# A change to a kernel

A Trainium2 kernel in Tile. Each change is traced through the code before it is run; then its result is given, and at the end why.

## The inputs

From the reference program:

~~~python
D_MODEL = 1024
BATCH = 1
SEQ = 1024
DEPTH = 2
CTX_LEN = 256
GRID_W = 64
N_EVEN = (DEPTH + 1) // 2
N_ODD = DEPTH // 2
NORM_EPS = 1e-6
F32 = jnp.float32
LRU_WIDTH = D_MODEL
LRU_HEADS = 8
LRU_HEAD_DIM = LRU_WIDTH // LRU_HEADS
LRU_CONV = 4
LRU_C = 8.0
S5_WIDTH = D_MODEL // 2
S5_GROUP = 16
S5_GROUPS = S5_WIDTH // S5_GROUP
S5_STATE = 64
S5_DT_MIN = 1e-3
S5_DT_MAX = 1e-1
EVEN_SPLITS = (LRU_WIDTH, 2 * LRU_WIDTH, 2 * LRU_WIDTH + S5_WIDTH)
EVEN_IN = 2 * LRU_WIDTH + 2 * S5_WIDTH
EVEN_MIX = LRU_WIDTH + S5_WIDTH
MLA_HEADS = 8
MLA_Q_RANK = 384
MLA_KV_RANK = 256
MLA_NOPE = 128
MLA_ROPE = 64
MLA_V = 128
MLA_WIDTH = MLA_HEADS * MLA_V
MLA_SPLITS = (MLA_Q_RANK, MLA_Q_RANK + MLA_KV_RANK, MLA_Q_RANK + MLA_KV_RANK + MLA_ROPE)
MLA_IN = MLA_Q_RANK + MLA_KV_RANK + MLA_ROPE + MLA_WIDTH
MLA_SCALE = 1.0 / math.sqrt(MLA_NOPE + MLA_ROPE)
ROPE_AXIS = MLA_ROPE // 2
ROPE_BASE = 10000.0
Q_BLOCK = 128
kernel_name = 'hybrid_rglru_s5_mla_prefix_dit'
~~~

The reference program's inputs, by name, type and shape:

~~~text
x: float32 [1, 1024, 1024]
c: float32 [1, 1024]
ctx: float32 [1, 256, 1024]
c_ctx: float32 [1024]
norm_g: float32 [2, 1024]
mod_w: float32 [2, 1024, 3072]
mod_b: float32 [2, 3072]
ev_w_in: float32 [1, 1024, 3072]
lru_conv_w: float32 [1, 4, 1024]
lru_conv_b: float32 [1, 1024]
lru_wr: float32 [1, 2, 8, 128, 128]
lru_br: float32 [1, 2, 1024]
lru_wi: float32 [1, 2, 8, 128, 128]
lru_bi: float32 [1, 2, 1024]
lru_lam: float32 [1, 2, 1024]
s5_lam_re: float32 [1, 2, 32, 64]
s5_lam_im: float32 [1, 2, 32, 64]
s5_log_dt: float32 [1, 2, 32, 64]
s5_b_re: float32 [1, 2, 32, 64, 16]
s5_b_im: float32 [1, 2, 32, 64, 16]
s5_c_re: float32 [1, 2, 32, 16, 64]
s5_c_im: float32 [1, 2, 32, 16, 64]
s5_d: float32 [1, 32, 16]
s5_glu_w: float32 [1, 512, 512]
s5_glu_b: float32 [1, 512]
ev_w_out: float32 [1, 1536, 1024]
mla_w_in: float32 [1, 1024, 1728]
mla_q_norm: float32 [1, 384]
mla_w_uq: float32 [1, 384, 1536]
mla_kv_norm: float32 [1, 256]
mla_w_ukv: float32 [1, 256, 2048]
mla_w_out: float32 [1, 1024, 1024]
final_g: float32 [1024]
~~~

## The kernel

This version passes the check below. Parts that the changes do not touch are left out, as marked.

~~~python
import math
from contextlib import ExitStack
import numpy as np
import concourse.bass as bass
import concourse.tile as tile
from concourse import mybir
F32 = mybir.dt.float32
F32R = mybir.dt.float32r
AF = mybir.ActivationFunctionType
ALU = mybir.AluOpType
PSUM = bass.MemoryType.PSUM
DRAM = bass.MemoryType.DRAM
NCTX, NLAT, NT = 256, 1024, 1280
BLK = ((0, 256), (256, 512), (768, 512))
SEG = ((0, 256, 1), (256, 1024, 0))
CH, NCH = 8, 160
EXT = NCH + 32
# ... lines 18 to 24 left out
EPS = 1e-6
SCALE = 1.0 / math.sqrt(192.0)
def shape_constants():
    ident = np.eye(128, dtype=np.float32)
# ... lines 29 to 35 left out
    kpow = np.stack([ang, mag], 1).astype(np.float32)
    c = np.arange(NCH)[None, :]
    tau = np.where(d == 0, c, np.where(c < 32, 31 - c, 191 - c)).astype(np.float32)
    e = np.arange(EXT)[None, :]
    mask = np.where(d == 0, e != 0, e != EXT - 1).astype(np.float32)
    dmask = np.zeros((4, 2, 16, 16), np.float32)
    dmask[:, 0] = np.eye(16)
    inv = np.float32(10000.0) ** (-np.arange(0, 32, 2, dtype=np.float32) / np.float32(32))
    t = np.arange(NLAT)
    row = (t // 64).astype(np.float32)[:, None] * inv
    col = (t % 64).astype(np.float32)[:, None] * inv
    cosr, sinr = [], []
    for a in (row, col):
        cosr += [np.cos(a).T, np.cos(a).T]
        sinr += [-np.sin(a).T, np.sin(a).T]
# ... lines 51 to 57 stand in the diff
def lay_out(x, c, ctx, c_ctx, norm_g, mod_w, mod_b, ev_w_in, lru_conv_w, lru_conv_b, lru_wr, lru_br,
            lru_wi, lru_bi, lru_lam, s5_lam_re, s5_lam_im, s5_log_dt, s5_b_re, s5_b_im, s5_c_re, s5_c_im,
            s5_d, s5_glu_w, s5_glu_b, ev_w_out, mla_w_in, mla_q_norm, mla_w_uq, mla_kv_norm, mla_w_ukv,
            mla_w_out, final_g):
    def chan(a):
        return a.reshape(*a.shape[:-1], -1, 128)
    def wtiles(w, n=128):
        k, m = w.shape
# ... lines 66 to 77 left out
    out["w_in"] = wtiles(ev_w_in[0])
# ... lines 79 to 104 left out
class Kernel:
    def __init__(self, ctx, tc, t):
        self.tc, self.nc, self.t = tc, tc.nc, t
# ... lines 108 to 116 stand in the diff
    def big(self, shape=(128, NT), dtype=F32, name="b"):
        self.n += 1
        return self.slots.tile(list(shape), dtype, name=f"{name}_{self.n}", tag="big", bufs=self.nslots)
# ... lines 120 to 127 stand in the diff
        hi = pool.tile(shape, F32R, name=f"{tag}_hi_{self.n}", tag=tag + "h", bufs=bufs)
        nc.scalar.copy(hi, raw)
        lo = pool.tile(shape, F32R, name=f"{tag}_lo_{self.n}", tag=tag + "l", bufs=bufs)
        nc.vector.tensor_sub(lo, raw, hi.bitcast(F32))
        return hi, lo
    def weights(self, src, k, n=128):
        nc = self.nc
        self.n += 1
        raw = self.wp.tile([128, k, n], F32, name=f"wraw_{self.n}", tag="wraw", bufs=2)
        nc.sync.dma_start(raw, src)
        return self.split(raw, self.wp, "w", 2, [128, k, n])
    def mm3(self, out, w, x, start, stop):
        mm = self.nc.tensor.matmul
        mm(out, w[0], x[0], start=start, stop=False)
        mm(out, w[0], x[1], start=False, stop=False)
        mm(out, w[1], x[0], start=False, stop=stop)
    def load_const(self):
        nc, t = self.nc, self.t
        def ld(name):
            a = self.const.tile(list(t[name].shape), F32, name=f"c_{name}", tag=f"c_{name}")
# ... lines 148 to 156 stand in the diff
        self.ones = c.tile([128, 128], F32, name="ones")
        nc.vector.memset(self.ones, 1.0)
        self.eps = c.tile([128, 1], F32, name="eps")
        nc.vector.memset(self.eps, EPS)
        self.half_pi = c.tile([128, 1], F32, name="half_pi")
        nc.vector.memset(self.half_pi, math.pi / 2)
# ... lines 163 to 198 stand in the diff
        LR, LI, LD = self.s5p[:, 0], self.s5p[:, 1], self.s5p[:, 2]
        sm = sp.tile([128, 12, 32], F32, name="s5small")
        dt, lr, th, n_, u, den, nr, fr, fi, x1, x2 = (sm[:, i] for i in range(11))
        self.s5_rho = c.tile([128, 32], F32, name="s5rho")
        self.s5_u8 = c.tile([128, 32], F32, name="s5u8")
        nc.scalar.activation(dt, LD, AF.Exp)
        tt(lr, LR, dt, ALU.mult)
        tt(th, LI, dt, ALU.mult)
        ts(n_, th, INV_2PI, MAGIC, ALU.mult, ALU.add)
        ts(n_, n_, -MAGIC, None, ALU.add)
        stt(u, n_, -C1, th, ALU.mult, ALU.add)
        stt(u, n_, -C2, u, ALU.mult, ALU.add)
# ... lines 211 to 220 stand in the diff
        nc.vector.tensor_copy(self.s5_u8, v[:, :, 18])
        sn = sp.tile([128, 32, NP], F32, name="s5sin")
        hs = sp.tile([128, 32, NP], F32, name="s5half")
        nc.scalar.activation(sn, v, AF.Sin, scale=TWO_PI)
        nc.scalar.activation(hs, v, AF.Sin, scale=ONE_PI)
        tt(hs, hs, hs, ALU.mult)
        ts(hs, hs, -2.0, 1.0, ALU.mult, ALU.add)
        tt(w, bc(lr, NP), kk(1), ALU.mult)
        nc.scalar.activation(w, w, AF.Exp)
# ... lines 230 to 253 left out
        tmp = sp.tile([128, 2, 32, 16], F32, name="s5tmp", tag="pad", bufs=2)
# ... lines 255 to 272 left out
        p4 = lambda a: a.unsqueeze(3).to_broadcast([128, 8, a.shape[2], 16])
        for ch in range(4):
            g0 = 8 * ch
            gs = slice(g0, g0 + 8)
            for k in range(2):
                V = self.big([128, 8, 8, 16], name="s5V")
                x = self.big([128, 8, 8, 16], name="s5x")
                pr, pi = p4(Pre[:, gs, 0:8]), p4(Pim[:, gs, 0:8])
                tt(V, pr, b4(bb[:, k, gs], 8), ALU.mult)
# ... lines 282 to 288 stand in the diff
                    nc.scalar.copy(st, pt)
                    b0 = (g0 + 4 * q) // 2
                    nc.gpsimd.dma_start(scr[b0:b0 + 2, :, k].rearrange("b p g n -> p b g n"),
                                        st.rearrange("p (b g) n -> p b g n", b=2))
            Cs = []
            for k in range(2):
                C = self.big([128, 8, 9, 16], name="s5C")
                x = self.big([128, 8, 9, 16], name="s5x")
                pr, pi = p4(Pre[:, gs, 8:17]), p4(Pim[:, gs, 8:17])
                tt(C, pr, b4(ccp[:, k, gs], 9), ALU.mult)
                tt(x, pi, b4(ccp[:, 1 - k, gs], 9), ALU.mult)
                if k == 0:
                    tt(C, C, x, ALU.subtract)
                else:
                    stt(C, C, -1.0, x, ALU.mult, ALU.subtract)
                for b in range(4):
                    nc.gpsimd.dma_start(scr[g0 // 2 + b, :, 2 + k],
# ... lines 306 to 312 stand in the diff
                    for k in range(2):
                        C = Cs[k][:, 4 * q + g4].rearrange("p m h -> p (m h)")
                        nc.tensor.matmul(o[:, 16:144], pads[k][:, g], C[:, 16:144], start=(k == 0), stop=(k == 1))
# ... lines 316 to 319 left out
                nc.scalar.copy(Kt[:, Q], pk)
                stt(Kt[:, Q, 0:16], self.dmask, self.s5d[:, Q:Q + 1], Kt[:, Q, 0:16], ALU.mult, ALU.add)
        dst = scr[:, :, 4].rearrange("(q b) p g n -> p q b g n", b=2)
        for j in range(8):
            for g4 in range(4):
                d = dst[16 * j:16 * j + 16, :, g4 // 2, g4 % 2]
                nc.gpsimd.dma_start(d[:, :, 16 * j:128], Kt[32 * g4:32 * g4 + 16, :, 0:(8 - j) * 16])
                if j:
# ... lines 328 to 380 stand in the diff
        nc.scalar.activation(e, e, AF.Exp, scale=-1.0)
        ts(s, e, 2.0, None, ALU.add)
        nc.vector.reciprocal(s, s)
        tt(s, s, e, ALU.mult)
        tt(s2, s, s, ALU.mult)
        ts(q, s2, 1.0 / 17, 1.0 / 15, ALU.mult, ALU.add)
        for k in (13, 11, 9, 7, 5, 3, 1):
            tt(q, q, s2, ALU.mult)
            ts(q, q, 1.0 / k, None, ALU.add)
# ... lines 390 to 392 left out
        self.lru_s = self.const.tile([128, 2, 8, 2], F32, name="lrus")
        ts(self.lru_s[:, 0], q, -8.0, None, ALU.mult)
        ts(self.lru_s[:, 1], q, 4.0, None, ALU.mult)
    def head_in(self, h):
        nc = self.nc
        x = self.big([128, NT], name="xa")
        u = self.big([128, NT], name="u")
        cw = lambda k: self.lru[:, h, k:k + 1]
# ... lines 401 to 429 stand in the diff
                for s, z in BLK:
                    p = self.bank([128, z], "g", 3)
                    self.mm3(p, (gw[0][:, q], gw[1][:, q]), tuple(a[:, s:s + z] for a in us), True, True)
                    k = 7 + 2 * d + q
                    nc.scalar.activation(o[:, s:s + z], p, AF.Sigmoid, bias=self.lru[:, h, k:k + 1])
            ri.append((r, i))
        ab = []
        for d in range(2):
            r, i = ri[d]
            a = self.big([128, NT], name="a")
            nc.scalar.activation(a, r, AF.Exp, scale=self.lru_s[:, 0, h, d:d + 1])
            nc.scalar.activation(r, r, AF.Tanh, scale=self.lru_s[:, 1, h, d:d + 1])
            ab.append(a)
        for d in range(2):
            nc.scalar.activation(ri[d][0], ri[d][0], AF.Sqrt)
        hs = []
        for d in range(2):
            (r, i), a = ri[d], ab[d]
            nc.vector.tensor_mul(i, i, u)
            stt(i, a, 1.0, i, ALU.add, ALU.mult)
            nc.vector.tensor_mul(i, i, r)
            if d == 0:
                scan(r, a, i, 0.0, ALU.mult, ALU.add)
            else:
                rv = lambda v, s, z: v[:, s:s + z][:, ::-1]
# ... lines 455 to 462 stand in the diff
        tt, ts, scan = nc.vector.tensor_tensor, nc.vector.tensor_scalar, nc.vector.tensor_tensor_scan
        def tl(shape, tag, bufs=1):
            return sp.tile(shape, F32, name=f"{tag}_{b}", tag=tag, bufs=bufs)
        w = tl([128, 5, 2, 128], "s5wt", 2)
        nc.sync.dma_start(w, self.s5scr[b])
        U = tl([128, 2, NCH], "U", 2)
        for g in range(2):
            c0 = (2 * b + g) * 16
# ... lines 471 to 482 left out
        nc.scalar.activation(cos, cos, AF.Sin, scale=-TWO_PI, bias=self.half_pi)
        rho = tl([128, 2, 2, EXT], "rho")
        for g in range(2):
            nc.scalar.activation(rho[:, :, g], self.mask.unsqueeze(1).to_broadcast([128, 2, EXT]), AF.Copy,
                                 scale=self.s5_rho[:, 2 * b + g:2 * b + g + 1])
# ... lines 488 to 512 left out
        tt(R, R, t2, ALU.add)
        p = self.bank([128, 2, NCH], "s5", 2)
# ... lines 515 to 518 left out
        y = tl([128, 2, NCH], "y")
        nc.scalar.copy(y, p)
# ... lines 521 to 549 stand in the diff
                p = self.bank([128, z], "g", 3)
                for kt in range(4):
                    self.mm3(p, (w[0][:, kt], w[1][:, kt]), (ys[kt][1][:, s:s + z], ys[kt][2][:, s:s + z]), kt == 0, kt == 3)
# ... lines 553 to 560 stand in the diff
        nc.scalar.copy(hi, m)
        lo = alloc([128, width], F32R, name="lo")
        nc.vector.tensor_sub(lo, m, hi.bitcast(F32))
# ... lines 564 to 615 stand in the diff
            nc.sync.dma_start(xr, self.t["xT"][dt])
            for (s, z), i in zip(BLK, (1, 0, 0)):
                p = self.bank([128, z], "mm", 3)
# ... lines 619 to 625 stand in the diff
            else:
# ... lines 627 to 639 stand in the diff
        for dt in range(8):
            al = self.big if dt < 3 else self.far
            hi = al([128, NT + 2], F32R, name="n1hi")
            lo = al([128, NT + 2], F32R, name="n1lo")
# ... lines 644 to 655 stand in the diff
    def proj1(self, nt, lat):
        nc = self.nc
        w = self.weights(self.t["mla_in"][nt], 8)
        n = NLAT if lat else NT
        o = self.big([128, n], name="pr")
        bias = self.wp.tile([128, 2], F32, name=f"bias{nt}", tag="bias", bufs=4)
        off = NCTX if lat else 0
        if lat:
            blocks = [(256 + 342 * i, 342) for i in range(3)]
        else:
            blocks = [(0, 258), (258, 512), (770, 512)]
        for s, z in blocks:
# ... lines 668 to 670 left out
            if s <= 256 < s + z:
                nc.vector.tensor_copy(bias, p[:, 256 - s:258 - s])
            for a, b in ((s, min(s + z, 256)), (max(s, 258), s + z)):
                if a < b:
                    t0 = a - (2 if a >= 258 else 0)
                    nc.vector.tensor_mul(o[:, t0 - off:t0 - off + b - a], p[:, a - s:b - s], self.rstd1[:, t0:t0 + b - a])
        return o, bias
    def low_rank(self, nts, lat, g0):
# ... lines 679 to 703 stand in the diff
        nc.vector.stream_shuffle(sw, src[:, s:s + NLAT], [(i + 16) % 32 for i in range(32)])
        nc.vector.tensor_mul(sw, sw, self.rope_t[1])
        nc.vector.tensor_mul(dst[:, s:s + NLAT], src[:, s:s + NLAT], self.rope_t[0])
        nc.vector.tensor_add(dst[:, s:s + NLAT], dst[:, s:s + NLAT], sw)
# ... lines 708 to 718 stand in the diff
            nc.vector.tensor_scalar(kr[:, s:s + z], kr[:, s:s + z], bias[:, i:i + 1], None, ALU.add)
        self.rope(kr, kr, NCTX)
        self.kr = self.split_big(kr)
        self.ckv = self.low_rank((1, 2), False, 27)
        self.cq = self.low_rank((3, 4, 5), True, 24)
        for h in range(8):
            g, bias = self.proj1(6 + h, True)
            nc.scalar.activation(g, g, AF.Silu, bias=bias[:, 1:2])
            nc.gpsimd.dma_start(self.gdr[h], g)
        self.queries()
    def make_q(self, nt):
        w = self.weights(self.t["w_uq"][nt], 3)
        for s in (0, 512):
            p = self.bank([128, 512], "mm", 3)
            for kt in range(3):
                self.mm3(p, (w[0][:, kt], w[1][:, kt]), tuple(a[:, s:s + 512] for a in self.cq[kt]), kt == 0, kt == 2)
            yield slice(s, s + 512), p
    def queries(self):
# ... lines 737 to 742 stand in the diff
                nc.scalar.copy(q[:, e], p)
            self.rope(q, q, 0)
            hi, lo = self.split_big(q, NLAT)
            for r in range(2):
                d = self.qrdr[2 * pr + r]
                own, other = slice(64 * r, 64 * r + 64), slice(64 - 64 * r, 128 - 64 * r)
                nc.gpsimd.dma_start(d[own], hi[own])
                nc.gpsimd.dma_start(d[other], lo[own])
# ... lines 751 to 757 left out
    def load_q(self, h):
# ... lines 759 to 765 left out
        sg = self.big([128, NLAT], name="sgl")
# ... lines 767 to 792 left out
    def attention(self):
        nc = self.nc
        self.rslots.release()
        self.at = self.pool("at", "right")
        self.odr = self.dram.tile([8, 128, NLAT], F32, name="odr")
        units = [(h, p) for h in range(8) for p in range(NLAT // 256)]
        st = {}
        mm = nc.tensor.matmul
        def products(u, e, d, s, z):
            h, p_ = u
            k, q, qr, _, _ = st[h]
            hb = 64 * (h % 2)
            c0 = 256 * p_ + 128 * e
# ... lines 806 to 811 left out
        class Rows:
# ... lines 813 to 816 left out
            def lat(r, n):
# ... lines 818 to 861 left out
        def finish(u, pv):
            h, p_ = u
            _, _, _, sg, o = st[h]
            cs = slice(256 * p_, 256 * p_ + 256)
# ... lines 866 to 868 left out
        with self.tc.manual_schedule():
# ... lines 870 to 878 left out
            kk, fs = self.make_k(0)
# ... lines 880 to 882 left out
            prev = None
            for n in range(len(units) + 1):
                u = units[n] if n < len(units) else None
                if u and u[0] < 7:
                    h, nxt = u[0] + 1, u[0] // 2 + 1
                    if u[1] == 0:
                        nq = self.load_q(h)
                        nk, fs = self.make_k(h)
# ... lines 891 to 958 left out
                if u:
                    prev = (u, (r0, r1), late_)
        self.at.release()
    def out1(self):
        nc = self.nc
        self.rslots = self.pool("D", "right")
        os = []
        for h in range(8):
            o = self.big([128, NLAT], name="o")
# ... lines 968 to 997 stand in the diff
def program(tc, t, upto=None):
# ... lines 999 to 1005 stand in the diff
    import concourse.bacc as bacc
    from concourse.bass_utils import run_bass_kernel_spmd
    arrays = lay_out(**{k: np.asarray(v) for k, v in inputs.items()})
    nc = bacc.Bacc("TRN2", target_bir_lowering=False, num_devices=1)
    t = {k: nc.dram_tensor(f"in_{k}", a.shape, F32, kind="ExternalInput").ap() for k, a in arrays.items()}
    t["out"] = nc.dram_tensor("out_xT", (8, 128, NLAT), F32, kind="ExternalOutput").ap()
# ... lines 1012 to 1015 left out
~~~

## The check

Each version is built for the chip and then run in the instruction-level simulator with its race detector on. The run must end, and the outputs must be finite and agree with the reference within bounds. A version can fail by a data race, a semaphore race, a deadlock, NaN or inf, wrong values, a read of memory that it has not written, or a refusal by the build. The simulator fills memory that was never written with NaN and refuses most reads of bytes that still belong to an earlier tile. Tile gives a tile its slot at its first write; tiles of one tag take their slots in the order in which the code first writes them, while other ready work may be reordered; a deadlock over slots is found when the kernel is built.

## Change 1, to the kernel above

~~~diff
--- before.py
+++ after.py
@@ -51,7 +51,7 @@
     cosr, sinr = np.concatenate(cosr, 0), np.concatenate(sinr, 0)
     rope = np.stack([np.concatenate([cosr, cosr], 0), np.concatenate([sinr, sinr], 0)], 1)
     return {
-        "ident": ident, "kpow": kpow, "tau": tau, "mask": mask,
+        "ident": ident, "sel": np.tile(np.eye(32, 2, dtype=np.float32), (4, 1)), "kpow": kpow, "tau": tau, "mask": mask,
         "dmask": dmask.reshape(128, 16), "rope": rope.astype(np.float32),
     }
 ROPE_ORDER = np.concatenate([np.arange(0, 16), np.arange(32, 48), np.arange(16, 32), np.arange(48, 64)])
@@ -108,9 +108,8 @@
         self.const = ctx.enter_context(tc.tile_pool(name="const", bufs=1))
         self.dram = ctx.enter_context(tc.tile_pool(name="dram", bufs=1, space=DRAM))
         self.n = 0
-    def pool(self, name, side="left", space=None):
-        kw = {"space": space} if space else {"side": side}
-        return self.tc.alloc_tile_pool(name=name, bufs=1, **kw)
+    def pool(self, name, side="left"):
+        return self.tc.alloc_tile_pool(name=name, bufs=1, side=side, reuse_waits="tile")
     def tl(self, pool, shape, tag, bufs, dtype=F32):
         self.n += 1
         return pool.tile(shape, dtype, name=f"{tag}_{self.n}", tag=tag, bufs=bufs)
@@ -120,8 +119,16 @@
     def far(self, shape=(128, NT), dtype=F32, name="f"):
         self.n += 1
         return self.rslots.tile(list(shape), dtype, name=f"{name}_{self.n}", tag="far", bufs=16)
+    def bslot(self, shape=(128, NT), dtype=F32, name="s"):
+        self.n += 1
+        return self.bp.tile(list(shape), dtype, name=f"{name}_{self.n}", tag="b", bufs=7)
     def bank(self, shape, tag, bufs):
-        return self.tl(self.ps, shape, tag, bufs)
+        n = math.prod(shape[1:])
+        p = self.tl(self.ps, [128, 512], tag, bufs)[:, 0:n]
+        if len(shape) == 2:
+            return p
+        names = "abc"[:len(shape) - 1]
+        return p.rearrange(f"p ({' '.join(names)}) -> p {' '.join(names)}", **dict(zip(names, shape[1:])))
     def split(self, raw, pool, tag, bufs, shape):
         nc = self.nc
         self.n += 1
@@ -148,9 +155,9 @@
             nc.sync.dma_start(a, t[name])
             return a
         self.cT = ld("cT")
-        self.mod_b, self.gains = ld("mod_b"), ld("gains")
         self.s5p = ld("s5p")
-        self.kpow, self.tau, self.mask = ld("kpow"), ld("tau"), ld("mask")
+        self.tau, self.mask = ld("tau"), ld("mask")
+        self.sel, self.mod_b, self.gains = ld("sel"), ld("mod_b"), ld("gains")
         self.ident = ld("ident")
         self.lru, self.dmask, self.s5d = ld("lru"), ld("dmask"), ld("s5d")
         c = self.const
@@ -163,36 +170,67 @@
         self.cs = c.tile([128, 8, 32], F32, name="cs")
         nc.vector.memset(self.cs, 0.0)
         nc.scalar.activation(self.cs[:, :, 0:2], self.cT, AF.Silu)
-    def modulate(self, parts, out):
+        self.gneg = c.tile([128, 29], F32, name="gneg")
+        nc.vector.tensor_scalar(self.gneg, self.gains[:, 0:29], -1.0, None, ALU.mult)
+        self.mod = {}
+        for layer, part in ((0, 0), (0, 1), (0, 2), (1, 0), (1, 1), (1, 2)):
+            self.mod[layer, part] = c.tile([128, 2, 8], F32, name=f"mod{layer}{part}")
+    def mod_load(self, runs, alloc):
         nc, t = self.nc, self.t
-        pm = self.bank([128, 512], "s5", 2)
+        tiles = []
+        for j in range(4):
+            m = alloc([128, 2, 512], name="mw")
+            c0 = 0
+            for layer, part, k0, nk in runs:
+                a = part * 1024 + 128 * k0
+                nc.sync.dma_start(m[:, :, c0:c0 + 128 * nk],
+                                  t["mod_w"][layer, 256 * j:256 * j + 256, a:a + 128 * nk].rearrange("(a p) c -> p a c", a=2))
+                c0 += 128 * nk
+            tiles.append(m)
+        return tiles
+    def mod_unit(self, runs, tiles, alloc, tag="s5", bufs=2):
+        nc = self.nc
+        pm = self.bank([128, 512], tag, bufs)
         for kt in range(8):
-            for q, (layer, part) in enumerate(parts):
-                mw = self.big([128, 1024], name="mw")
-                nc.sync.dma_start(mw, t["mod_w"][layer, kt * 128:(kt + 1) * 128, part * 1024:(part + 1) * 1024])
-                for s in range(2):
-                    b = 2 * q + s
-                    nc.tensor.matmul(pm[32 * b:32 * b + 32, :], self.cs[:, kt, :], mw[:, s * 512:(s + 1) * 512],
-                                     start=(kt == 0), stop=(kt == 7))
-        row = self.big([128, 512], name="mrow")
+            g = 32 * (kt % 4)
+            nc.tensor.matmul(pm[g:g + 32, :], self.cs[:, kt, :], tiles[kt // 2][:, kt % 2], start=(kt < 4), stop=(kt >= 4))
+        row = alloc([128, 512], name="mrow")
         nc.vector.tensor_copy(row, pm)
-        pt = self.bank([128, 4, 4, 32], "s5", 2)
+        pt = self.bank([128, 4, 2], tag, bufs)
         for cc in range(4):
-            nc.tensor.transpose(pt[:, cc].rearrange("p b i -> p (b i)"), row[:, cc * 128:(cc + 1) * 128], self.ident)
-        for q, (layer, part) in enumerate(parts):
-            bias = self.mod_b[:, layer, part].rearrange("p (b cc) -> p cc b", b=2)
+            nc.tensor.matmul(pt[:, cc], row[:, 128 * cc:128 * cc + 128], self.sel, start=True, stop=True)
+        c0 = 0
+        for layer, part, k0, nk in runs:
             for i in range(2):
-                nc.vector.tensor_add(out[q][:, i].rearrange("p (b cc) -> p cc b", b=2),
-                                     pt[:, :, 2 * q:2 * q + 2, i], bias)
-    def norm_scale(self, mod_sc, layer):
-        g = self.gains[:, 8 * layer:8 * layer + 8]
+                nc.vector.tensor_add(self.mod[layer, part][:, i, k0:k0 + nk], pt[:, c0:c0 + nk, i],
+                                     self.mod_b[:, layer, part, k0:k0 + nk])
+            c0 += nk
+    def norm_scale(self, layer, k0, nk):
+        sc = self.mod[layer, 1]
+        g = self.gneg[:, 8 * layer + k0:8 * layer + k0 + nk]
         for i in range(2):
-            self.nc.vector.scalar_tensor_tensor(mod_sc[:, i], mod_sc[:, i], 1.0, g, ALU.add, ALU.mult)
-    def rstd_from(self, banks, out, n, off=0):
-        nc = self.nc
+            self.nc.vector.scalar_tensor_tensor(sc[:, i, k0:k0 + nk], sc[:, i, k0:k0 + nk], 1.0, g, ALU.add, ALU.mult)
+    def neg_rstd(self, banks, tmp, n):
+        nc = self.nc
+        r, t, u = tmp
         for ps, s, z in banks:
-            nc.scalar.activation(out[:, s:s + z], ps[:, 0:z], AF.Sqrt, bias=self.eps, scale=1.0 / n)
-        nc.vector.reciprocal(out, out)
+            e = slice(s, s + z)
+            nc.scalar.activation(r[:, e], ps, AF.Ln, bias=self.eps, scale=1.0 / n)
+        for ps, s, z in banks:
+            e = slice(s, s + z)
+            nc.scalar.activation(r[:, e], r[:, e], AF.Exp, scale=-0.5)
+            nc.scalar.activation(t[:, e], r[:, e], AF.Square, scale=math.sqrt(0.5 / n))
+            nc.vector.scalar_tensor_tensor(u[:, e], ps, n * EPS, t[:, e], ALU.add, ALU.mult)
+            nc.vector.scalar_tensor_tensor(u[:, e], u[:, e], -1.5, r[:, e], ALU.add, ALU.mult)
+        return u
+    def column_sums(self, acc, n=NT, tag="g", bufs=3):
+        blocks = BLK if n == NT else [(s, min(512, n - s)) for s in range(0, n, 512)]
+        banks = []
+        for s, z in blocks:
+            p = self.bank([128, z], tag, bufs)
+            self.nc.tensor.matmul(p, self.ones, acc[:, s:s + z], start=True, stop=True)
+            banks.append((p, s, z))
+        return banks
     def s5_setup(self):
         nc, t, c, sp = self.nc, self.t, self.const, self.sp
         tt, ts, stt = nc.vector.tensor_tensor, nc.vector.tensor_scalar, nc.vector.scalar_tensor_tensor
@@ -211,10 +249,12 @@
         stt(u, n_, -C3, u, ALU.mult, ALU.add)
         ts(u, u, INV_2PI, None, ALU.mult)
         NP = 19
-        v = sp.tile([128, 32, NP], F32, name="s5v")
-        w = sp.tile([128, 32, NP], F32, name="s5w")
+        v = sp.tile([128, 32, NP], F32, name="s5v", tag="st", bufs=2)
+        w = sp.tile([128, 32, NP], F32, name="s5w", tag="st", bufs=2)
         bc = lambda a, k: a.unsqueeze(2).to_broadcast([128, 32, k])
-        kk = lambda i: self.kpow[:, i].unsqueeze(1).to_broadcast([128, 32, NP])
+        kpow = sp.tile([128, 2, NP], F32, name="s5k")
+        nc.sync.dma_start(kpow, t["kpow"])
+        kk = lambda i: kpow[:, i].unsqueeze(1).to_broadcast([128, 32, NP])
         tt(v, bc(u, NP), kk(0), ALU.mult)
         ts(w, v, MAGIC, -MAGIC, ALU.add, ALU.add)
         tt(v, v, w, ALU.subtract)
@@ -282,7 +322,7 @@
                 tt(x, pi, b4(bb[:, 1 - k, gs], 8), ALU.mult)
                 tt(V, V, x, ALU.subtract if k == 0 else ALU.add)
                 for q in range(2):
-                    pt = self.bank([128, 4, 128], "mm", 3)
+                    pt = self.bank([128, 4, 128], "s5", 2)
                     for g in range(4):
                         nc.tensor.transpose(pt[:, g], V[:, 4 * q + g].rearrange("p j h -> p (j h)"), self.ident)
                     st = sp.tile([128, 4, 128], F32, name=f"s5st{ch}{k}{q}", tag="st", bufs=2)
@@ -306,7 +346,7 @@
                                         C[:, 2 * b:2 * b + 2, 1:9].rearrange("p g m h -> p g (m h)"))
                 Cs.append(C)
             for q in range(2):
-                pk = self.bank([128, 144], "g", 3)
+                pk = self.bank([128, 144], "s5", 2)
                 for g4 in range(4):
                     g = g0 + 4 * q + g4
                     o = pk[32 * g4:32 * g4 + 32]
@@ -328,53 +368,78 @@
                     nc.gpsimd.dma_start(d[:, :, 0:16 * j], Kt[32 * g4 + 16:32 * g4 + 32, :, (9 - j) * 16:144])
     def norm0(self):
         nc, t = self.nc, self.t
-        self.sh0 = self.const.tile([128, 2, 8], F32, name="sh0")
-        self.sc0 = self.const.tile([128, 2, 8], F32, name="sc0")
         xt = []
         for kt in range(8):
             x = self.big([128, NT], name="xT")
             nc.sync.dma_start(x, t["xT"][kt])
             xt.append(x)
-        self.modulate(((0, 0), (0, 1)), (self.sh0, self.sc0))
-        self.norm_scale(self.sc0, 0)
-        st = [self.bank([128, z], "g", 3) for _, z in BLK]
-        for kt in range(8):
+        runs = [((0, 0, 2 * u, 2), (0, 1, 2 * u, 2)) for u in range(4)]
+        mw = [self.mod_load(r, self.far) for r in runs]
+        acc = self.big([128, NT], name="acc0")
+        nc.scalar.activation(acc, xt[0], AF.Square)
+        for kt in range(1, 8):
             sq = self.big([128, NT], name="sq")
             nc.scalar.activation(sq, xt[kt], AF.Square)
-            for (s, z), p in zip(BLK, st):
-                nc.tensor.matmul(p, self.ones, sq[:, s:s + z], start=(kt == 0), stop=(kt == 7))
-        rstd = self.big([128, NT], name="rstd0")
-        self.rstd_from([(p, s, z) for (s, z), p in zip(BLK, st)], rstd, 1024)
+            nc.vector.tensor_add(acc, acc, sq)
+        banks = self.column_sums(acc)
+        rstd = self.neg_rstd(banks, [self.big(name="rs0") for _ in range(3)], 1024)
         self.n0 = []
-        for kt in range(8):
-            x = xt[kt]
-            hi = self.far(dtype=F32R, name="n0hi")
-            lo = self.far(dtype=F32R, name="n0lo")
-            for s, z, i in SEG:
-                e = slice(s, s + z)
-                nc.vector.scalar_tensor_tensor(x[:, e], x[:, e], self.sc0[:, i, kt:kt + 1], rstd[:, e], ALU.mult, ALU.mult)
-                sh = self.sh0[:, i, kt:kt + 1]
-                nc.scalar.activation(hi[:, e], x[:, e], AF.Identity, bias=sh)
-                nc.vector.scalar_tensor_tensor(lo[:, e], x[:, e], sh, hi.bitcast(F32)[:, e], ALU.add, ALU.subtract)
-            self.n0.append((hi, lo))
-    def w_in(self, nt, evac, tag="mm"):
-        w = self.weights(self.t["w_in"][nt], 8)
-        for s, z in BLK:
-            p = self.bank([128, z], tag, 3)
+        sh, sc = self.mod[0, 0], self.mod[0, 1]
+        for u in range(4):
+            self.mod_unit(runs[u], mw[u], self.row)
+            self.norm_scale(0, 2 * u, 2)
+            for kt in (2 * u, 2 * u + 1):
+                x = xt[kt]
+                hi = self.far(dtype=F32R, name="n0hi")
+                lo = self.far(dtype=F32R, name="n0lo")
+                for s, z, i in SEG:
+                    e = slice(s, s + z)
+                    nc.vector.scalar_tensor_tensor(x[:, e], x[:, e], sc[:, i, kt:kt + 1], rstd[:, e], ALU.mult, ALU.mult)
+                    b = sh[:, i, kt:kt + 1]
+                    nc.scalar.activation(hi[:, e], x[:, e], AF.Identity, bias=b)
+                    nc.vector.scalar_tensor_tensor(lo[:, e], x[:, e], b, hi.bitcast(F32)[:, e], ALU.add, ALU.subtract)
+                self.n0.append((hi, lo))
+    def row(self, shape, name):
+        return self.tl(self.const, shape, name, 1)
+    def w_in(self, nts, evacs):
+        ws = [self.weights(self.t["w_in"][nt], 8) for nt in nts]
+        ps = [[self.bank([128, z], tag, 3) for _, z in BLK] for tag, _ in zip(("mm", "g"), nts)]
+        def part(w, p, b, kt):
+            s, z = BLK[b]
+            self.mm3(p[b], (w[0][:, kt], w[1][:, kt]), tuple(a[:, s:s + z] for a in self.n0[kt]), kt == 0, kt == 7)
+        if len(nts) == 1:
+            for b in range(3):
+                for kt in range(8):
+                    part(ws[0], ps[0], b, kt)
+        else:
             for kt in range(8):
-                self.mm3(p, (w[0][:, kt], w[1][:, kt]), tuple(a[:, s:s + z] for a in self.n0[kt]), kt == 0, kt == 7)
-            evac(p, s, z)
-    def ub(self, i):
-        nc = self.nc
-        u = self.big([128, CH, NCH], name="uT")
-        def evac(p, s, z):
-            nc.scalar.copy(u[:, :, s // CH:(s + z) // CH], p.rearrange("p (c j) -> p j c", j=CH))
-        self.w_in(16 + i, evac, "mm" if i % 2 == 0 else "g")
-        nc.gpsimd.dma_start(self.udr[128 * i:128 * i + 128], u)
+                for w, p in zip(ws, ps):
+                    for b in range(3):
+                        part(w, p, b, kt)
+        for evac, p in zip(evacs, ps):
+            for b, (s, z) in enumerate(BLK):
+                evac(p[b], s, z)
+    def raw_in(self, nts, outs, chunked):
+        nc = self.nc
+        evacs, tiles = [], []
+        for _ in nts:
+            if chunked:
+                o = self.big([128, CH, NCH], name="raw")
+                def evac(p, s, z, o=o):
+                    nc.scalar.copy(o[:, :, s // CH:(s + z) // CH], p.rearrange("p (c j) -> p j c", j=CH))
+            else:
+                o = self.big([128, NT], name="raw")
+                def evac(p, s, z, o=o):
+                    nc.scalar.copy(o[:, s:s + z], p)
+            evacs.append(evac)
+            tiles.append(o)
+        self.w_in(nts, evacs)
+        for o, d in zip(tiles, outs):
+            nc.gpsimd.dma_start(d, o)
     def lru_prep(self):
         nc = self.nc
         lam = self.lru[:, :, 5:7]
-        sp = self.const.tile([128, 4, 8, 2], F32, name="lrusp")
+        sp = self.big([128, 4, 8, 2], name="lrusp")
         e, s, s2, q = (sp[:, i] for i in range(4))
         tt, ts, stt = nc.vector.tensor_tensor, nc.vector.tensor_scalar, nc.vector.scalar_tensor_tensor
         nc.scalar.activation(e, lam, AF.Abs)
@@ -401,29 +466,21 @@
         def evac(p, s, z):
             nc.scalar.copy(x[:, s:s + z], p)
             nc.scalar.activation(u[:, s:s + z], p, AF.Identity, bias=cw(4), scale=cw(2))
-        self.w_in(h, evac)
+        self.w_in((h,), (evac,))
         stt = nc.vector.scalar_tensor_tensor
         for s, z, _ in SEG:
             for k, d in ((0, -2), (1, -1), (3, 1)):
                 a, b = s + max(0, -d), s + z - max(0, d)
                 stt(u[:, a:b], x[:, a + d:b + d], cw(k), u[:, a:b], ALU.mult, ALU.add)
-        uh = self.big([128, NT], F32R, name="uh")
-        nc.scalar.copy(uh, u)
-        ul = self.big([128, NT], F32R, name="ul")
-        nc.vector.tensor_sub(ul, u, uh.bitcast(F32))
-        sg = self.big([128, NT], name="sg")
-        def evac_g(p, s, z):
-            nc.scalar.activation(sg[:, s:s + z], p, AF.Silu)
-        self.w_in(8 + h, evac_g)
-        return u, (uh, ul), sg
-    def head_mix(self, h, u, us, sg):
+        return u, self.split_big(u)
+    def head_mix(self, h, u, us):
         nc = self.nc
         stt, scan = nc.vector.scalar_tensor_tensor, nc.vector.tensor_tensor_scan
         ri = []
         for d in range(2):
-            raw = self.tl(self.sp, [128, 2, 128], "gwraw", 3)
+            raw = self.tl(self.gp, [128, 2, 128], "gwraw", 2)
             nc.sync.dma_start(raw, self.t["gate_w"][h, :, 2 * d:2 * d + 2])
-            gw = self.split(raw, self.sp, "gw", 3, [128, 2, 128])
+            gw = self.split(raw, self.gp, "gw", 2, [128, 2, 128])
             r = self.big([128, NT], name="r")
             i = self.big([128, NT], name="i")
             for q, o in ((0, r), (1, i)):
@@ -455,8 +512,7 @@
                 scan(rv(r, 0, NCTX), rv(a, 0, NCTX), rv(i, 0, NCTX), 0.0, ALU.mult, ALU.add)
                 scan(rv(r, NCTX, NLAT), rv(a, NCTX, NLAT), rv(i, NCTX, NLAT), r[:, 0:1], ALU.mult, ALU.add)
             hs.append(r)
-        nc.vector.tensor_add(hs[0], hs[0], hs[1])
-        nc.vector.tensor_mul(hs[0], hs[0], sg)
+        nc.gpsimd.tensor_add(hs[0], hs[0], hs[1])
         nc.gpsimd.dma_start(self.mixdr[h], hs[0])
     def s5_batch(self, b):
         nc, sp = self.nc, self.sp
@@ -521,29 +577,18 @@
         for g in range(2):
             c0 = (2 * b + g) * 16
             nc.gpsimd.dma_start(self.ydr[c0:c0 + 16].rearrange("h j c -> j h c"), y[:, g])
-    def s5_gate(self):
-        nc = self.nc
-        sgb = []
-        for i in range(4):
-            s_ = self.big([128, CH, NCH], name="sgb")
-            def evac(p, s, z, s_=s_):
-                nc.scalar.activation(s_[:, :, s // CH:(s + z) // CH], p.rearrange("p (c j) -> p j c", j=CH), AF.Silu)
-            self.w_in(20 + i, evac)
-            sgb.append(s_)
-        return sgb
-    def s5_out(self, sgb):
+    def s5_out(self):
         nc = self.nc
         ys = []
         for i in range(4):
-            y = self.big([128, NT], name="yg")
+            y = self.far([128, NT], name="yg")
             nc.sync.dma_start(y, self.ydr[128 * i:128 * i + 128].rearrange("p j c -> p (j c)"))
             nc.scalar.activation(y, y, AF.Gelu_apprx_tanh)
-            yh = self.big([128, NT], F32R, name="yh")
-            nc.scalar.copy(yh, y)
-            yl = self.big([128, NT], F32R, name="yl")
-            nc.vector.tensor_sub(yl, y, yh.bitcast(F32))
-            ys.append((y, yh, yl))
+            ys.append((y, *self.split_big(y, alloc=self.far)))
         for i in range(4):
+            gb = self.big([128, CH, NCH], name="gb")
+            nc.sync.dma_start(gb, self.gbdr[128 * i:128 * i + 128])
+            nc.scalar.activation(gb, gb, AF.Silu)
             w = self.weights(self.t["glu_w"][i], 4)
             g = self.big([128, NT], name="glu")
             for s, z in BLK:
@@ -553,8 +598,16 @@
                 nc.scalar.activation(g[:, s:s + z], p, AF.Sigmoid, bias=self.gains[:, 29 + i:30 + i])
             nc.vector.tensor_mul(g, g, ys[i][0])
             m = self.big([128, NT], name="mixb")
-            nc.vector.tensor_mul(m.rearrange("p (c j) -> p j c", j=CH), g.rearrange("p (j c) -> p j c", j=CH), sgb[i])
-            self.mix[8 + i] = self.split_big(m)
+            nc.vector.tensor_mul(m.rearrange("p (c j) -> p j c", j=CH), g.rearrange("p (j c) -> p j c", j=CH), gb)
+            self.mix[8 + i] = self.split_big(m, alloc=self.bslot if i < 3 else self.big)
+    def mix_a(self, h):
+        nc = self.nc
+        m, g = self.big(name="mixa"), self.big(name="ga")
+        nc.sync.dma_start(m, self.mixdr[h])
+        nc.sync.dma_start(g, self.gadr[h])
+        nc.scalar.activation(g, g, AF.Silu)
+        nc.vector.tensor_mul(m, m, g)
+        self.mix[h] = self.split_big(m, alloc=self.big if h in (2, 3) else self.far)
     def split_big(self, m, width=NT, alloc=None):
         nc, alloc = self.nc, alloc or self.big
         hi = alloc([128, width], F32R, name="hi")
@@ -564,52 +617,55 @@
         return hi, lo
     def layer0(self):
         nc, tc = self.nc, self.tc
-        self.udr = self.dram.tile([512, CH, NCH], F32, name="udr")
-        self.ydr = self.dram.tile([512, CH, NCH], F32, name="ydr")
-        self.mixdr = self.dram.tile([8, 128, NT], F32, name="mixdr")
-        self.x1dr = self.dram.tile([8, 128, NT], F32, name="x1dr")
+        dr = lambda name, shape: self.dram.tile(shape, F32, name=name)
+        self.udr, self.ydr, self.gbdr = (dr(n, [512, CH, NCH]) for n in ("udr", "ydr", "gbdr"))
+        self.mixdr, self.gadr, self.x1dr = (dr(n, [8, 128, NT]) for n in ("mixdr", "gadr", "x1dr"))
         self.slots, self.nslots = self.pool("L"), 11
         self.wp = self.pool("wp", "right")
         self.rslots = self.pool("n0", "right")
         self.norm0()
+        self.gp = self.pool("gw")
+        self.sp = self.pool("setup")
+        urows = lambda d, i: d[128 * i:128 * i + 128]
+        self.raw_in((16, 17), [urows(self.udr, i) for i in (0, 1)], True)
         self.lru_prep()
-        self.sp = self.pool("setup")
+        heads = {0: self.head_in(0)}
         self.s5_setup()
+        self.raw_in((18, 19), [urows(self.udr, i) for i in (2, 3)], True)
         self.sp.release()
         self.sp = self.pool("sp")
-        for i in range(4):
-            self.ub(i)
-        prev = None
         for h in range(8):
-            cur = self.head_in(h)
-            if prev is not None:
-                self.head_mix(h - 1, *prev)
+            if h < 7:
+                heads[h + 1] = self.head_in(h + 1)
+            self.head_mix(h, *heads.pop(h))
             self.s5_batch(2 * h)
             self.s5_batch(2 * h + 1)
-            prev = cur
-        self.head_mix(7, *prev)
+            if h == 0:
+                gate = [((0, 2, 4 * u, 4),) for u in range(2)]
+                for r in gate:
+                    self.mod_unit(r, self.mod_load(r, self.big), self.row)
+        for i in range(4):
+            self.raw_in((20 + i,), [urows(self.gbdr, i)], True)
+        for h in range(8):
+            self.raw_in((8 + h,), [self.gadr[h]], False)
         self.sp.release()
+        self.gp.release()
+        self.bp = self.pool("B")
+        self.mix = [None] * 12
+        self.s5_out()
+        for h in range(8):
+            self.mix_a(h)
+        self.out0()
+        self.bp.release()
         self.slots.release()
-        self.slots, self.nslots = self.pool("B"), 19
-        self.mix = [None] * 12
-        sgb = self.s5_gate()
-        self.rslots.release()
-        self.rslots = self.pool("C", "right")
-        self.s5_out(sgb)
-        for h in range(8):
-            m = self.big(name="mixa")
-            nc.sync.dma_start(m, self.mixdr[h])
-            self.mix[h] = self.split_big(m, alloc=self.far)
-        k = self.const
-        self.gt0, self.sh1, self.sc1, self.gt1 = (k.tile([128, 2, 8], F32, name=n) for n in ("gt0", "sh1", "sc1", "gt1"))
-        self.modulate(((0, 2), (1, 0)), (self.gt0, self.sh1))
-        self.modulate(((1, 1), (1, 2)), (self.sc1, self.gt1))
-        self.norm_scale(self.sc1, 1)
-        self.out0()
+        self.slots, self.nslots = self.pool("B1"), 19
+        self.rstd1 = self.neg_rstd(self.sums1, [self.big(name="rs1") for _ in range(3)], 1024)
     def out0(self):
         nc = self.nc
         order = [8, 9, 10, 11, 0, 1, 2, 3, 4, 5, 6, 7]
-        acc = self.big([128, NT], name="acc1")
+        runs = [((1, part, 4 * u, 4),) for part in (1, 0, 2) for u in range(2)]
+        gt = self.mod[0, 2]
+        acc = self.bslot([128, NT], name="acc1")
         for dt in range(8):
             ws = [self.weights(self.t["w_out"][dt, :, 6 * i:6 * i + 6], 6) for i in range(2)]
             xr = self.big([128, NT], name="xr")
@@ -619,7 +675,7 @@
                 for n, kt in enumerate(order):
                     w = ws[kt // 6]
                     self.mm3(p, (w[0][:, kt % 6], w[1][:, kt % 6]), tuple(a[:, s:s + z] for a in self.mix[kt]), n == 0, n == 11)
-                nc.vector.scalar_tensor_tensor(xr[:, s:s + z], p, self.gt0[:, i, dt:dt + 1], xr[:, s:s + z], ALU.mult, ALU.add)
+                nc.vector.scalar_tensor_tensor(xr[:, s:s + z], p, gt[:, i, dt:dt + 1], xr[:, s:s + z], ALU.mult, ALU.add)
             nc.gpsimd.dma_start(self.x1dr[dt], xr)
             if dt == 0:
                 nc.scalar.activation(acc, xr, AF.Square)
@@ -627,13 +683,10 @@
                 sq = self.big([128, NT], name="sq1")
                 nc.scalar.activation(sq, xr, AF.Square)
                 nc.vector.tensor_add(acc, acc, sq)
-        self.rstd1 = self.big([128, NT], name="rstd1")
-        banks = []
-        for s, z in BLK:
-            p = self.bank([128, z], "g", 3)
-            nc.tensor.matmul(p, self.ones, acc[:, s:s + z], start=True, stop=True)
-            banks.append((p, s, z))
-        self.rstd_from(banks, self.rstd1, 1024)
+            if dt < 6:
+                self.mod_unit(runs[dt], self.mod_load(runs[dt], self.far), self.row)
+        self.norm_scale(1, 0, 8)
+        self.sums1 = self.column_sums(acc)
     def norm1(self):
         nc = self.nc
         self.n1 = []
@@ -644,12 +697,12 @@
             x = self.big([128, NT + 2], name="n1x")
             nc.sync.dma_start(x[:, 0:256], self.x1dr[dt, :, 0:256])
             nc.sync.dma_start(x[:, 258:], self.x1dr[dt, :, 256:])
-            nc.vector.tensor_copy(x[:, 256:258], self.sh1[:, ::-1, dt])
+            nc.vector.tensor_copy(x[:, 256:258], self.mod[1, 0][:, ::-1, dt])
             nc.scalar.copy(hi[:, 256:258], x[:, 256:258])
             nc.vector.tensor_sub(lo[:, 256:258], x[:, 256:258], hi.bitcast(F32)[:, 256:258])
             for s, z, i in ((0, 256, 1), (258, NLAT, 0)):
                 e = slice(s, s + z)
-                sc = self.sc1[:, i, dt:dt + 1]
+                sc = self.mod[1, 1][:, i, dt:dt + 1]
                 nc.scalar.activation(hi[:, e], x[:, e], AF.Copy, scale=sc)
                 nc.vector.scalar_tensor_tensor(lo[:, e], x[:, e], sc, hi.bitcast(F32)[:, e], ALU.mult, ALU.subtract)
             self.n1.append((hi, lo))
@@ -679,25 +732,31 @@
         nc = self.nc
         n = NLAT if lat else NT
         segs = ((0, NLAT, 1),) if lat else ((0, NCTX, 0), (NCTX, NLAT, 1))
-        blocks = ((0, 512), (512, 512)) if lat else BLK
         os = []
-        banks = [self.bank([128, z], "g", 3) for _, z in blocks]
         for m, nt in enumerate(nts):
             o, bias = self.proj1(nt, lat)
-            sq = self.big([128, n], name="sq")
             for s, z, i in segs:
                 nc.vector.tensor_scalar(o[:, s:s + z], o[:, s:s + z], bias[:, i:i + 1], None, ALU.add)
-            nc.scalar.activation(sq, o, AF.Square)
-            for (s, z), p in zip(blocks, banks):
-                nc.tensor.matmul(p, self.ones, sq[:, s:s + z], start=(m == 0), stop=(m == len(nts) - 1))
             os.append(o)
-        r = self.big([128, n], name="rq")
-        self.rstd_from([(p, s, z) for (s, z), p in zip(blocks, banks)], r, 128 * len(nts))
+            if m == 0:
+                acc = self.big([128, n], name="acc")
+                nc.scalar.activation(acc, o, AF.Square)
+            else:
+                sq = self.big([128, n], name="sq")
+                nc.scalar.activation(sq, o, AF.Square)
+                nc.vector.tensor_add(acc, acc, sq)
+        r = self.neg_rstd(self.column_sums(acc, n), [self.big([128, n], name="rq") for _ in range(3)], 128 * len(nts))
         res = []
         for m, o in enumerate(os):
-            nc.vector.scalar_tensor_tensor(o, o, self.gains[:, g0 + m:g0 + m + 1], r, ALU.mult, ALU.mult)
+            nc.vector.scalar_tensor_tensor(o, o, self.gneg[:, g0 + m:g0 + m + 1], r, ALU.mult, ALU.mult)
             res.append(self.split_big(o, n, self.far if lat else self.big))
         return res
+    def load_rope(self):
+        self.rope_t = []
+        for i in range(2):
+            r = self.big([128, NLAT], name="rope")
+            self.nc.sync.dma_start(r, self.t["rope"][:, i])
+            self.rope_t.append(r)
     def rope(self, dst, src, s):
         nc = self.nc
         sw = self.big([128, NLAT], name="sw")
@@ -708,11 +767,7 @@
     def layer1(self):
         nc, tc = self.nc, self.tc
         self.norm1()
-        self.rope_t = []
-        for i in range(2):
-            r = self.big([128, NLAT], name="rope")
-            nc.sync.dma_start(r, self.t["rope"][:, i])
-            self.rope_t.append(r)
+        self.load_rope()
         self.gdr = self.dram.tile([8, 128, NLAT], F32, name="gdr")
         kr, bias = self.proj1(0, False)
         for s, z, i in ((0, NCTX, 0), (NCTX, NLAT, 1)):
@@ -737,6 +792,7 @@
         nc = self.nc
         self.qdr = self.dram.tile([8, 128, 2, NLAT], F32R, name="qdr")
         self.qrdr = self.dram.tile([8, 128, NLAT], F32R, name="qrdr")
+        self.load_rope()
         for pr in range(4):
             q = self.big([128, NLAT], name="qr")
             for e, p in self.make_q(8 + pr):
@@ -968,30 +1024,31 @@
             nc.sync.dma_start(o, self.odr[h])
             os.append(self.split_big(o, NLAT, self.far))
         xs = []
-        st = [self.bank([128, 512], "g", 3) for _ in range(2)]
+        accs = [self.big([128, 512], name="acc2") for _ in range(2)]
         for dt in range(8):
             w = self.weights(self.t["w_o"][dt], 8)
             x = self.big([128, NLAT], name="x1")
             nc.sync.dma_start(x, self.x1dr[dt, :, NCTX:])
-            sq = self.big([128, NLAT], name="sq2")
             for b in range(2):
-                s = 512 * b
+                e = slice(512 * b, 512 * b + 512)
                 p = self.bank([128, 512], "mm", 3)
                 for kt in range(8):
-                    self.mm3(p, (w[0][:, kt], w[1][:, kt]), tuple(a[:, s:s + 512] for a in os[kt]), kt == 0, kt == 7)
-                nc.vector.scalar_tensor_tensor(x[:, s:s + 512], p, self.gt1[:, 0, dt:dt + 1], x[:, s:s + 512], ALU.mult, ALU.add)
-                nc.scalar.activation(sq[:, s:s + 512], x[:, s:s + 512], AF.Square)
-                nc.tensor.matmul(st[b], self.ones, sq[:, s:s + 512], start=(dt == 0), stop=(dt == 7))
+                    self.mm3(p, (w[0][:, kt], w[1][:, kt]), tuple(a[:, e] for a in os[kt]), kt == 0, kt == 7)
+                nc.vector.scalar_tensor_tensor(x[:, e], p, self.mod[1, 2][:, 0, dt:dt + 1], x[:, e], ALU.mult, ALU.add)
+                if dt == 0:
+                    nc.scalar.activation(accs[b], x[:, e], AF.Square)
+                else:
+                    sq = self.big([128, 512], name="sq2")
+                    nc.scalar.activation(sq, x[:, e], AF.Square)
+                    nc.vector.tensor_add(accs[b], accs[b], sq)
             xs.append(x)
-        r = self.big([128, NLAT], name="rf")
         for b in range(2):
-            s = 512 * b
-            nc.scalar.activation(r[:, s:s + 512], st[b], AF.Sqrt, bias=self.eps, scale=1.0 / 1024)
-            nc.vector.reciprocal(r[:, s:s + 512], r[:, s:s + 512])
+            r = self.neg_rstd(self.column_sums(accs[b], 512), [self.big([128, 512], name="rf") for _ in range(3)], 1024)
+            e = slice(512 * b, 512 * b + 512)
             for dt in range(8):
                 x = xs[dt]
-                nc.vector.scalar_tensor_tensor(x[:, s:s + 512], x[:, s:s + 512], self.gains[:, 16 + dt:17 + dt], r[:, s:s + 512], ALU.mult, ALU.mult)
-                nc.sync.dma_start(self.t["out"][dt, :, s:s + 512], x[:, s:s + 512])
+                nc.vector.scalar_tensor_tensor(x[:, e], x[:, e], self.gneg[:, 16 + dt:17 + dt], r, ALU.mult, ALU.mult)
+                nc.sync.dma_start(self.t["out"][dt, :, e], x[:, e])
         self.slots.release()
         self.rslots.release()
         self.wp.release()
@@ -999,7 +1056,7 @@
     with ExitStack() as ctx:
         k = Kernel(ctx, tc, t)
         for phase in ((k.load_const, k.layer0, k.layer1), (k.attention,), (k.out1,)):
-            with tc.tile_pool(name="ps", bufs=1, space=PSUM) as k.ps:
+            with tc.tile_pool(name="ps", bufs=1, space=PSUM, reuse_waits="tile") as k.ps:
                 for step in phase:
                     step()
 def kernel(**inputs):
~~~

### Trace

1. Hunks in order.
- Constants: `sel` [128,2] added; `kpow` moves from const to the setup pool.
- `pool` takes `reuse_waits="tile"`; `bslot` adds 7 slots of tag "b"; `bank` always takes a [128,512] tile.
- `gneg`, six `mod` tiles, `mod_load`/`mod_unit`, `neg_rstd` and `column_sums` replace `modulate`/`rstd_from`.
- s5 setup: v and w share tag "st"; transposes and `pk` use PSUM tag "s5".
- norm0, `w_in`, `raw_in`, lru_prep, head_in/head_mix: gates now go raw through `gbdr`/`gadr`; gate weights live in `gp`.
- s5_out, mix_a, layer0, out0, norm1, low_rank, rope, out1: far/bslot/big allocations, the negated rstd, square sums in SBUF.

2. PSUM. Every `bank` tile is 2 KiB, one bank. Tags "mm" 3, "g" 3, "s5" 2 make 8. Shapes [128,4,128]=512, [128,2,160]=320, [128,4,2]=8 and 144 all fit the slice and the rearrange. The phase's budget is exactly met.

3. `mod_unit` arithmetic. Does `pm` lose partial sums? kt=0..3 write quadrants 0,32,64,96 with `start=(kt < 4)`; kt=4..7 return to the same quadrants with start false. The Trainium skill's PSUM page says the start clear covers the bank in the quadrants written only, so four groups in four quadrants are independent. M=32 fills each quadrant, so `tensor_copy(row, pm)` reads only written words. `sel` is eye(32,2) stacked four times; `row.T @ sel` adds rows 0,32,64,96 into column 0 and 1,33,65,97 into column 1. Each pair kt, kt+4 is counted once. The four `pt` matmuls start separately on disjoint columns; clearing bits leaves data. Closed.

4. Indices. `"(a p) c -> p a c"` on 256 rows gives kt=2j+a, read as `tiles[kt // 2][:, kt % 2]`. norm0's unit u has two runs of 256 columns: chunks 0,1 are part 0 and 2,3 part 1, matching `c0 += nk`. The last unit covers k=6,7. out0 runs are (1,1),(1,0),(1,2), two halves each, for dt=0..5; `norm_scale(1, 0, 8)` follows all. (0,2) is written at h==0, before out0 reads `gt`. Every mod part has its writer.

5. Signs. r≈1/sqrt(v); t=0.5r²/n; u=(ps+n·eps)·t=0.5·v·r²; then (u−1.5)·r, a Newton step, negated. Gains are negated in `gneg`: products in norm0, low_rank (columns 24..28) and out1 (16..23) are positive. Layer 1: norm1 multiplies x by the negated scale, proj1 by negative rstd1, while the shift columns 256:258 bypass both. `bias` therefore keeps its sign. Each STT has at most one PSUM input, legal on Vector.

6. far slots in norm0. 16 `mw` tiles fill all 16. n0hi/n0lo of u=0 need four: `mod_unit(runs[0])` has read exactly `mw[0]` before them, so they are released. The same holds for u=1..3. big: 8 x + acc + 2 sq = 11; r and t take sq slots, u takes acc's after the column sums. No cycle.

7. big in the head loop: head h holds u, uh, ul; head h+1 holds three; r0,i0,r1,i1 make 10; a0 makes 11; a1 needs a slot from uh/ul, which the last gate matmul releases earlier. The mod_load of 4 at h==0 comes after head_mix, with three held. Setup holds three from head 0 and Kt, leaving 7 for V,x,C,x pairs.

8. out0. ys take 12 far; mix heads 0,1 take the other 4; heads 4..7 take eight freed ys slots. In out0, 12 stay live and each unit's 4 mw make 16; the next unit waits only on the previous unit's matmuls. bslot: three hi/lo pairs plus acc1 = 7. big: mix[11], 2 and 3 hold 6, leaving 5 for xr and sq. Does any held tile wait on a later one? Not here.

9. Layer 1 big, 19 slots. rstd1, n1 6, kr 2, ckv 4 = 13 once the first rope pair is released, which `load_rope` in queries makes possible. cq: three o =16, acc 17, sq 18. Then r, t, u with acc: u reuses acc's slot, at most 19. far: n1 10 + cq 6 = 16. The count is exact, and it closes.

10. Is `st` sharing safe? `st` tiles need the slots of v and w. Printed uses end at `nc.scalar.activation(w, w, AF.Exp)`; lines 230 to 253 are left out, so whether Pre or Pim stays in v or w is not shown. No printed line keeps them alive.

11. Space at the B1 phase, bytes, if slots pad to 32. 35 slots of 5128 padded to 5152 = 180320; wp 6·4096+128 = 24704; sum 205024. Const: cT 64, sel 32, mod_b 192, gains 160, s5p 384, tau 640, mask 768, ident 512, lru 352, dmask 64, s5d 32, ones 512, eps and half_pi 64, cs 1024, gneg 128, mods 384, rho and u8 256, lru_s 128, mrow 2048 = 7744. Total 212768 of about 212,800, so next to nothing is free. Some shapes are inferred from their uses, but the sum fits; moving kpow and lrusp out is what leaves room. In L plus B: 56320+35840 replaces 19 slots, so less is used. The attention phase's at-pool total cannot be formed; const grows there by about 1.8 KB.

12. Data through DRAM. `raw_in` writes `gbdr` as [j,c] per row and s5_out reads it the same way; `gadr` is plain and mix_a reads it plain. SiLU is applied after the load. Both are Tile DRAM tiles, so the store-load order is tracked. Does `evac` in the loop capture the wrong tile? `o=o` binds it. GpSimd `tensor_add` on hs touches SBUF only.

13. Pools: left order L, gw, setup/sp; sp then gp release, B opens and closes, then L. Last in, first out. sums1 banks stay in `ps`, read after the B1 pool opens. acc's reader is the column matmul, and Tile waits on it before reusing those bytes.

14. Weighing: no printed step fails. The riskiest access is the n0hi first write into a full far pool, closed by `self.mod_unit(runs[u], mw[u], self.row)` preceding it; the tight SBUF total remains the residual doubt. A pass is forecast.

Verdict before the run: it passes the check (chance of passing: 77 in 100).

### Result

The version passed the check.

## Why change 1 passed

A near version deadlocked:

~~~text
DeadlockException: Deadlock detected!
Tile sq_814_7057 (needed by I-7058, InstActivation from kernel.py::746) is waiting for a slot of tag 'big' of pool 'B1' (bufs=19); all of that tag's slots are held by acc_800_6876, hi_768_6567, hi_790_6779, hi_792_6784, lo_769_6569, lo_791_6781, lo_793_6786, n1hi_735_6372, n1hi_738_6384, n1hi_741_6396, n1lo_736_6373, n1lo_739_6385, n1lo_742_6397, pr_796_6794, pr_803_6884, pr_810_6975, rope_759_6468, rope_760_6470, rs1_734_6356.
Tile mm_835_7189 (needed by I-7190, InstMatmult from kernel.py::148) is waiting for a slot of tag 'mm' of pool 'ps' (bufs=3); all of that tag's slots are held by mm_829_7100, mm_830_7127, mm_831_7153.
[cut]
~~~

From that version to this one:

~~~diff
--- before.py
+++ after.py
@@ -752,4 +752,10 @@
             res.append(self.split_big(o, n, self.far if lat else self.big))
         return res
+    def load_rope(self):
+        self.rope_t = []
+        for i in range(2):
+            r = self.big([128, NLAT], name="rope")
+            self.nc.sync.dma_start(r, self.t["rope"][:, i])
+            self.rope_t.append(r)
     def rope(self, dst, src, s):
         nc = self.nc
@@ -762,9 +768,5 @@
         nc, tc = self.nc, self.tc
         self.norm1()
-        self.rope_t = []
-        for i in range(2):
-            r = self.big([128, NLAT], name="rope")
-            nc.sync.dma_start(r, self.t["rope"][:, i])
-            self.rope_t.append(r)
+        self.load_rope()
         self.gdr = self.dram.tile([8, 128, NLAT], F32, name="gdr")
         kr, bias = self.proj1(0, False)
@@ -791,4 +793,5 @@
         self.qdr = self.dram.tile([8, 128, 2, NLAT], F32R, name="qdr")
         self.qrdr = self.dram.tile([8, 128, NLAT], F32R, name="qrdr")
+        self.load_rope()
         for pr in range(4):
             q = self.big([128, NLAT], name="qr")
~~~

The place where the two versions part is tag `big` of pool `B1`, 19 slots, at the third product of the `cq` call of `low_rank`. The rule, from the check text and the message: a tile whose last reader is still ahead keeps its slot, and a first write with no free slot waits; when every holder's remaining readers can only run after that write, the build finds a deadlock.

In the near version one `rope_t` pair served both `self.rope(kr, kr, NCTX)` and the later `self.rope(q, q, 0)`, so it lived through `low_rank`. The message's holders are rs1 1, n1 6, the `kr` split 2, the `ckv` splits 4, rope 2, acc 1 and pr 3: 19. `sq_814_7057` was the 20th, and the rope readers in `queries` come after it. The `mm` wait is likely a consequence.

Here `self.load_rope()` at the head of `queries` makes a second pair. The first pair's last reader is then the `kr` call, the holders are 17, and `sq` is the 18th. Then `r` and `t` sit beside three `pr` and acc, and `u` can take acc's slot after `column_sums`: at most 19.

The earlier kernel kept one long-lived pair but summed squares in PSUM, with no acc tile: 1+6+2+4+2+3 plus `sq` was exactly 19.

The trace in hindsight. The forecast was right. Step 9 decided it: it counted 13 "once the first rope pair is released", named `load_rope` in `queries` as what allows that, and reached 18 at `sq`; the message confirms the count with two more held. Step 10 rested on lines 230 to 253, left out, and step 11 inferred some shapes and could not form the attention total; the pass settles both for the build and the simulator. A chip run: not run.

To carry over. When a sum moves from PSUM into a tile of an exactly full tag, recount the live tiles at the peak, including tables kept only for a later reader, and check whether each table is reloaded before that reader.
